# Late input projection reordered: Q and K chunks at the head of stages 1 and 2, with new PSUM banks for their products and transposes

A Trainium2 kernel in raw Bass, reviewed for correctness before it was run.

## The reference

~~~python
import math
import jax, jax.numpy as jnp
from jax import lax
import numpy as np
D_MODEL = 1024
BATCH = 1
SEQ = 1024
DEPTH = 1
HEAD_DIM = 64
N_HEADS_A = 8
WIDTH_A = N_HEADS_A * HEAD_DIM
DILATED_PATTERNS = ((128, 1), (512, 4), (2048, 16))
N_HEADS_B = 4
DIFF_DIM = HEAD_DIM
DIFF_V_DIM = 2 * DIFF_DIM
WIDTH_B = N_HEADS_B * DIFF_V_DIM
MIX_WIDTH = WIDTH_A + WIDTH_B
IN_PROJ_COLS = 3 * WIDTH_A + 3 * WIDTH_B
ROPE_THETA = 500000.0
ROT_DIM = HEAD_DIM // 4
BLOCK = 128
NORM_EPS = 1e-6
ATTN_SCALE = 1.0 / math.sqrt(HEAD_DIM)
PEER_HEADS = 8
N_KEYS = 128
N_EXPERTS = N_KEYS * N_KEYS
KEY_DIM = 128
PEER_TOPK = 16
TOKEN_CHUNK = 128
kernel_name = "hybrid_dilated_diffattn_peer"
def rms_norm(x, g):
    x32 = x.astype(jnp.float32)
    y = x32 * lax.rsqrt(jnp.mean(x32 * x32, axis=-1, keepdims=True) + NORM_EPS)
    return (y * g.astype(jnp.float32)).astype(x.dtype)
def rope_tables(seq_len):
    pos = jnp.arange(seq_len, dtype=jnp.float32)
    inv_freq = ROPE_THETA ** (-jnp.arange(0, ROT_DIM, 2, dtype=jnp.float32) / ROT_DIM)
    ang = pos[:, None] * inv_freq[None, :]
    return jnp.cos(ang), jnp.sin(ang)
def apply_partial_rope(x, cos, sin):
    half = ROT_DIM // 2
    shape = (x.shape[1],) + (1,) * (x.ndim - 3) + (half,)
    c = cos.reshape(shape).astype(x.dtype)
    s = sin.reshape(shape).astype(x.dtype)
    x1 = x[..., :half]
    x2 = x[..., half:ROT_DIM]
    return jnp.concatenate([x1 * c - x2 * s, x2 * c + x1 * s, x[..., ROT_DIM:]], axis=-1)
def dilated_branch(q, k, v, window, dilation):
    B, H, S, Dh = q.shape
    w_s = window // dilation
    assert w_s <= BLOCK
    chunk = dilation * BLOCK
    L_pad = -(-S // chunk) * chunk
    pad = ((0, 0), (0, 0), (0, L_pad - S), (0, 0))
    Ls = L_pad // dilation
    nb = Ls // BLOCK
    def to_blocks(a):
        a = jnp.pad(a, pad).reshape(B, H, Ls, dilation, Dh).transpose(0, 1, 3, 2, 4)
        return a.reshape(B, H, dilation, nb, BLOCK, Dh)
    def band(a):
        prev = jnp.pad(a, ((0, 0), (0, 0), (0, 0), (1, 0), (0, 0), (0, 0)))[:, :, :, :-1]
        return jnp.concatenate([prev, a], axis=4)
    qb = to_blocks(q)
    kb = band(to_blocks(k))
    vb = band(to_blocks(v))
    s = jnp.einsum('bhrnqd,bhrnkd->bhrnqk', qb, kb,
                   preferred_element_type=jnp.float32) * ATTN_SCALE
    qi = jnp.arange(BLOCK)[:, None]
    kj = jnp.arange(2 * BLOCK)[None, :]
    dist = qi + BLOCK - kj
    blk = jnp.arange(nb)[:, None, None]
    valid = (dist >= 0) & (dist <= w_s) & (blk * BLOCK + kj - BLOCK >= 0)
    s = jnp.where(valid, s, -jnp.inf)
    m = jnp.max(s, axis=-1, keepdims=True)
    p = jnp.exp(s - m)
    denom = jnp.sum(p, axis=-1)
    o = jnp.einsum('bhrnqk,bhrnkd->bhrnqd', p, vb) / denom[..., None]
    lse = m[..., 0] + jnp.log(denom)
    o = o.reshape(B, H, dilation, Ls, Dh).transpose(0, 1, 3, 2, 4).reshape(B, H, L_pad, Dh)[:, :, :S]
    lse = lse.reshape(B, H, dilation, Ls).transpose(0, 1, 3, 2).reshape(B, H, L_pad)[:, :, :S]
    return o, lse
def dilated_mixture(q, k, v):
    outs, lses = [], []
    for window, dilation in DILATED_PATTERNS:
        o, lse = dilated_branch(q, k, v, window, dilation)
        outs.append(o)
        lses.append(lse)
    o = jnp.stack(outs)
    w = jax.nn.softmax(jnp.stack(lses), axis=0)
    return jnp.sum(w[..., None] * o, axis=0)
def diff_attention(q, k, v, lam):
    B, H, _, S, dd = q.shape
    Dv = v.shape[-1]
    nq = S // BLOCK
    qb = q.reshape(B, H, 2, nq, BLOCK, dd).transpose(3, 0, 1, 2, 4, 5)
    starts = jnp.arange(nq, dtype=jnp.int32) * BLOCK
    kpos = jnp.arange(S, dtype=jnp.int32)
    def attend(args):
        qblk, start = args
        s = jnp.einsum('bhcqd,bhckd->bhcqk', qblk, k,
                       preferred_element_type=jnp.float32) * ATTN_SCALE
        causal = (start + jnp.arange(BLOCK, dtype=jnp.int32))[:, None] >= kpos[None, :]
        p = jax.nn.softmax(jnp.where(causal, s, -jnp.inf), axis=-1)
        a = p[:, :, 0] - lam * p[:, :, 1]
        return jnp.einsum('bhqk,bhkd->bhqd', a, v)
    o = lax.map(attend, (qb, starts))
    return o.transpose(1, 0, 3, 2, 4).reshape(B, S, H, Dv)
def peer_layer(x, w_q, sub_keys, u_table, v_table):
    B, S, D = x.shape
    T = B * S
    tok = x.reshape(T, D)
    q = (tok @ w_q).reshape(T, PEER_HEADS, 2, KEY_DIM)
    s = jnp.einsum('thcd,hckd->thck', q, sub_keys, preferred_element_type=jnp.float32)
    s1, i1 = lax.top_k(s[:, :, 0], PEER_TOPK)
    s2, i2 = lax.top_k(s[:, :, 1], PEER_TOPK)
    cand = (s1[..., :, None] + s2[..., None, :]).reshape(T, PEER_HEADS, PEER_TOPK * PEER_TOPK)
    top, pos = lax.top_k(cand, PEER_TOPK)
    e1 = jnp.take_along_axis(i1, pos // PEER_TOPK, axis=-1)
    e2 = jnp.take_along_axis(i2, pos % PEER_TOPK, axis=-1)
    idx = e1 * N_KEYS + e2
    gates = jax.nn.softmax(top, axis=-1)
    n_chunks = T // TOKEN_CHUNK
    def expert_chunk(args):
        xc, ic, gc = args
        u = u_table[ic]
        act = jax.nn.gelu(jnp.einsum('cd,chkd->chk', xc, u), approximate=False) * gc.astype(xc.dtype)
        v = v_table[ic]
        return jnp.einsum('chk,chkd->cd', act, v)
    out = lax.map(expert_chunk, (tok.reshape(n_chunks, TOKEN_CHUNK, D),
                                 idx.reshape(n_chunks, TOKEN_CHUNK, PEER_HEADS, PEER_TOPK),
                                 gates.reshape(n_chunks, TOKEN_CHUNK, PEER_HEADS, PEER_TOPK)))
    return out.reshape(B, S, D)
def setup_inputs(seed: int = 0) -> dict:
    key = jax.random.key(seed)
    ks = jax.random.split(key, 19)
    f32 = jnp.float32
    L = DEPTH
    def nrm(k, shape, scale):
        return jax.random.normal(k, shape, f32) * scale
    def gain(k, shape):
        return 1.0 + 0.02 * jax.random.normal(k, shape, f32)
    return {
        "x": jax.random.normal(ks[0], (BATCH, SEQ, D_MODEL), f32),
        "attn_norm_g": gain(ks[1], (L, D_MODEL)),
        "w_in": nrm(ks[2], (L, D_MODEL, IN_PROJ_COLS), D_MODEL ** -0.5),
        "q_norm_a": gain(ks[3], (L, HEAD_DIM)),
        "k_norm_a": gain(ks[4], (L, HEAD_DIM)),
        "out_norm_a": gain(ks[5], (L, WIDTH_A)),
        "q_norm_b": gain(ks[6], (L, DIFF_DIM)),
        "k_norm_b": gain(ks[7], (L, DIFF_DIM)),
        "lambda_q1": nrm(ks[8], (L, DIFF_DIM), 0.1),
        "lambda_k1": nrm(ks[9], (L, DIFF_DIM), 0.1),
        "lambda_q2": nrm(ks[10], (L, DIFF_DIM), 0.1),
        "lambda_k2": nrm(ks[11], (L, DIFF_DIM), 0.1),
        "out_norm_b": gain(ks[12], (L, WIDTH_B)),
        "w_out": nrm(ks[13], (L, MIX_WIDTH, D_MODEL), MIX_WIDTH ** -0.5),
        "ffn_norm_g": gain(ks[14], (L, D_MODEL)),
        "w_peer_q": nrm(ks[15], (L, D_MODEL, PEER_HEADS * 2 * KEY_DIM), D_MODEL ** -0.5),
        "peer_sub_keys": nrm(ks[16], (L, PEER_HEADS, 2, N_KEYS, KEY_DIM), KEY_DIM ** -0.5),
        "peer_u": nrm(ks[17], (L, N_EXPERTS, D_MODEL), D_MODEL ** -0.5),
        "peer_v": nrm(ks[18], (L, N_EXPERTS, D_MODEL), (PEER_HEADS * PEER_TOPK) ** -0.5),
    }
def reference(x, attn_norm_g, w_in, q_norm_a, k_norm_a, out_norm_a, q_norm_b, k_norm_b,
              lambda_q1, lambda_k1, lambda_q2, lambda_k2, out_norm_b, w_out,
              ffn_norm_g, w_peer_q, peer_sub_keys, peer_u, peer_v):
    B, S, D = x.shape
    cos, sin = rope_tables(S)
    h = x
    for l in range(DEPTH):
        xn = rms_norm(h, attn_norm_g[l])
        proj = xn @ w_in[l]
        qa, ka, va, qb, kb, vb = jnp.split(
            proj, np.cumsum([WIDTH_A, WIDTH_A, WIDTH_A, WIDTH_B, WIDTH_B])[:].tolist(), axis=-1)
        qa = apply_partial_rope(rms_norm(qa.reshape(B, S, N_HEADS_A, HEAD_DIM), q_norm_a[l]), cos, sin)
        ka = apply_partial_rope(rms_norm(ka.reshape(B, S, N_HEADS_A, HEAD_DIM), k_norm_a[l]), cos, sin)
        va = va.reshape(B, S, N_HEADS_A, HEAD_DIM)
        oa = dilated_mixture(qa.transpose(0, 2, 1, 3), ka.transpose(0, 2, 1, 3), va.transpose(0, 2, 1, 3))
        oa = rms_norm(oa.transpose(0, 2, 1, 3), out_norm_a[l].reshape(N_HEADS_A, HEAD_DIM))
        oa = oa.reshape(B, S, WIDTH_A).astype(x.dtype)
        lam_init = 0.8 - 0.6 * math.exp(-0.3 * l)
        lam = (jnp.exp(jnp.sum(lambda_q1[l].astype(jnp.float32) * lambda_k1[l].astype(jnp.float32)))
               - jnp.exp(jnp.sum(lambda_q2[l].astype(jnp.float32) * lambda_k2[l].astype(jnp.float32)))
               + lam_init)
        qb = apply_partial_rope(rms_norm(qb.reshape(B, S, N_HEADS_B, 2, DIFF_DIM), q_norm_b[l]), cos, sin)
        kb = apply_partial_rope(rms_norm(kb.reshape(B, S, N_HEADS_B, 2, DIFF_DIM), k_norm_b[l]), cos, sin)
        vb = vb.reshape(B, S, N_HEADS_B, DIFF_V_DIM).transpose(0, 2, 1, 3)
        ob = diff_attention(qb.transpose(0, 2, 3, 1, 4), kb.transpose(0, 2, 3, 1, 4), vb, lam)
        ob = rms_norm(ob, out_norm_b[l].reshape(N_HEADS_B, DIFF_V_DIM)) * (1.0 - lam_init)
        ob = ob.reshape(B, S, WIDTH_B).astype(x.dtype)
        h = h + jnp.concatenate([oa, ob], axis=-1) @ w_out[l]
        hn = rms_norm(h, ffn_norm_g[l])
        h = h + peer_layer(hn, w_peer_q[l], peer_sub_keys[l], peer_u[l], peer_v[l]).astype(x.dtype)
    return h.astype(x.dtype)
_drawn_inputs = setup_inputs
def setup_inputs(seed=0):
    import zlib
    import numpy as np
    out = dict(_drawn_inputs(seed))
    spreads = {}
    factors = {'q_norm_a': 4.501,
     'k_norm_a': 5.583,
     'out_norm_a': 16.509,
     'q_norm_b': 5.618,
     'k_norm_b': 6.036,
     'lambda_k1': 8.0,
     'lambda_q2': 8.0,
     'out_norm_b': 21.368,
     'ffn_norm_g': 30.651}
    for name, (base, spread) in spreads.items():
        noise = np.random.default_rng([zlib.crc32(name.encode()), seed]).standard_normal(out[name].shape)
        drawn = base * np.exp(spread * noise) if base else spread * noise
        out[name] = __import__('jax').numpy.asarray(drawn.astype(out[name].dtype))
    for name, factor in factors.items():
        out[name] = (out[name] * factor).astype(out[name].dtype)
    return out
~~~

## The kernel before

This version passed the check below.

Parts that the change does not touch are left out, as marked.

~~~python
import math
from contextlib import ExitStack
import numpy as np
import concourse.bass as bass
from concourse import mybir
F32 = mybir.dt.float32
U32 = mybir.dt.uint32
BF16 = mybir.dt.bfloat16
ALU = mybir.AluOpType
ACT = mybir.ActivationFunctionType
AX_X = mybir.AxisListType.X
P = 128
SEQ, D = 1024, 1024
TILES = SEQ // P
KC = D // P
HD = 64
HEADS_A, HEADS_B = 8, 4
MAPS = HEADS_A + 2 * HEADS_B
PATTERNS = ((128, 1), (512, 4), (2048, 16))
COLS = 512
ROT = HD // 4
HALF = ROT // 2
SCALE = 1.0 / math.sqrt(HD)
EPS = 1e-6
LAM_INIT = 0.8 - 0.6 * math.exp(0.0)
PH, NK, TOPK = 8, 128, 16
PICKS = PH * TOPK
NEG = -1e30
MASK_W = 2 * SEQ - P
SLOTS = 64
LAG = 24
ROWS_STEP = 38
OFFSET = 5
ROWS_AT = ROWS_STEP + OFFSET
STRETCHED = 4
LAST_STAGE = TILES
NARROW = 3
IN_PSUM = 2
GROUPS = PICKS // TOPK
RU, RV = 5, 6
RW = 4
RD = 6
PAIR = 2
TOKS = P // PAIR
CUT = 256
PIECES = D // CUT
PRE_SLOTS = 18
EARLY = 3
Q_CHUNKS, K_CHUNKS, V_CHUNKS = (0, 1, 6, 7), (2, 3, 8, 9), (4, 5, 10, 11)
EARLY_ORDER = Q_CHUNKS + K_CHUNKS + V_CHUNKS
LATE_ORDER = V_CHUNKS[0:2] + Q_CHUNKS + V_CHUNKS[2:4] + K_CHUNKS
LOAD_CHUNKS = EARLY_ORDER + EARLY_ORDER + LATE_ORDER
TILE_GROUPS = ((0,), (1, 2), (3, 4, 5, 6, 7))
SLOTS_0 = tuple(OFFSET + s for s in (17, 18, 26, 33, 34, 35, 37, 38, 40, 41, 43, 44, 46, 47, 49, 50, 51, 52, 53, 54, 55, 56, 57, 58))
SLOTS_12 = tuple(range(OFFSET, OFFSET + 60, 2))
X_PLACES = ((-1, 0), (-1, 7), (-1, 10), (0, 63), (1, 0), (1, 1), (1, 2), (1, 3))
RX, RY = 5, 3
def lin(e, s):
    return e * SLOTS + s if e >= 0 else s - PRE_SLOTS
def slot_of(t, k):
    return k + (min(k // 2, OFFSET) if t >= STRETCHED else OFFSET)
class Unit:
    def __init__(self, n, tile, chunk, load, place):
        self.n, self.tile, self.chunk, self.load, self.place = n, tile, chunk, load, place
        self.is_v = chunk in V_CHUNKS
        self.is_q = chunk in Q_CHUNKS
        self.part = (V_CHUNKS if self.is_v else Q_CHUNKS if self.is_q else K_CHUNKS).index(chunk)
        self.gain = 2 * (self.part // 2) + (0 if self.is_q else 1)
        e, s = place
        self.slot = lin(e, s)
        self.pause = 1 if e == 0 and s < OFFSET + 20 else 0
        if e < 0:
            self.bank = (("acc", 0), ("acc", 1), ("O", 0))[n % 3]
        elif e == 0 and s < OFFSET + 30:
            self.bank = "acc", n % 2
        elif e == 0:
            self.bank = "O", 0
        elif s < OFFSET + 20:
            self.bank = ("S", "T")[(s - OFFSET) // 2 % 2], 1
        else:
            self.bank = "O", 0
def list_units():
    places = [(-1, s) for s in range(3, 15)] + [(0, s) for s in SLOTS_0] + [(e, s) for e in (1, 2) for s in SLOTS_12]
    units = []
    for load, chunk in enumerate(LOAD_CHUNKS):
        for tile in TILE_GROUPS[load // len(EARLY_ORDER)]:
            units.append(Unit(len(units), tile, chunk, load, places[len(units)]))
    turned = stored = 0
    for u in units:
        u.before = max((o.n for o in units[:u.n] if o.bank == u.bank), default=None)
        u.turn = u.store = None
        if not u.is_v:
            u.turn, turned = turned, turned + 1
        if u.is_q and u.tile:
            u.store, stored = stored, stored + 1
        u.first = all(o.load != u.load for o in units[:u.n])
        u.last = all(o.load != u.load for o in units[u.n + 1:])
    return units
UNITS = list_units()
UNIT_AT = {u.slot: u for u in UNITS}
LOADS = len(LOAD_CHUNKS)
MID_LOAD = len(EARLY_ORDER)
LATE_LOAD = min(u.load for u in UNITS if u.tile >= EARLY)
LATE_UNIT = min(u.n for u in UNITS if u.tile >= EARLY)
LAST_OF_LOAD = {u.load: u for u in UNITS if u.last}
TURNS = sum(not u.is_v for u in UNITS)
def rows_at(e, s):
    return divmod(max(lin(e, s) + SLOTS - ROWS_AT, 0), SLOTS)
MOVE_PICK = PICKS * IN_PSUM + 2 * (SLOTS + OFFSET + 1 - ROWS_AT)
def step_at(t, s):
    for k in range(SLOTS - OFFSET):
        if slot_of(t, k) == s:
            return k
    return None
def x_at(e, s, back):
    found = [t for t, place in enumerate(X_PLACES) if lin(*place) == lin(e, s) - back]
    return found[0] if found else None
def turned_x_at(e, s):
# ... lines 119 to 129 left out
def turns_of(tile):
    return 1 + max(u.turn for u in UNITS if u.tile == tile and not u.is_v)
def stores_of(tile):
    return 1 + max(u.store for u in UNITS if u.tile == tile and u.is_q)
def products_of(tile):
    return 1 + max(u.n for u in UNITS if u.tile == tile)
def w_out_chunks(t):
    return KC if 0 < t < EARLY else 0
def w_chunks(t):
    return 2 * PH + w_out_chunks(t)
def w_first(t):
    return sum(w_chunks(i) for i in range(t))
# ... lines 142 to 146 left out
W_LIST = [(t, i) for t in range(TILES) for i in range(w_chunks(t))]
# ... lines 148 to 159 left out
def hybrid_layer(nc, x, attn_norm_g, w_in, q_norm_a, k_norm_a, out_norm_a, q_norm_b, k_norm_b,
# ... lines 161 to 164 left out
    with ctx:
        def sb(name, shape, dt=F32):
            return ctx.enter_context(nc.sbuf_tensor(name, shape, dt))
        def sem(name):
            return ctx.enter_context(nc.semaphore(name))
        def signal(name, per_tile, unit=1):
            return Signal(sem(name), per_tile, unit)
        q_dram = nc.dram_tensor("q_scratch", [TILES, P, KC * P], F32, kind="Internal").ap()
        ident = sb("ident", [P, P])
        KT = sb("KT", [P, KC, SEQ])
        V = sb("V", [P, TILES, D])
        keysT = sb("keysT", [P, 2 * PH, NK])
        gain_o = sb("gain_o", [P, KC])
        gain_f = sb("gain_f", [P, KC])
        neg_lam = sb("neg_lam", [P, 1])
        BIG = 34624
# ... lines 181 to 194 left out
        S = carve(2 * SEQ).rearrange("p (b n) -> p b n", b=2)
        turned = carve(KC * P).rearrange("p (k n) -> p k n", k=KC)
        QT_flat = carve(KC * P)
        QT = QT_flat.rearrange("p (k n) -> p k n", k=KC)
# ... lines 199 to 205 left out
        cand = carve(2 * PICKS)
        top_c = carve(2 * PICKS).rearrange("p (h c n) -> p h c n", h=PH, c=2)
        top_s = carve(PICKS).rearrange("p (h n) -> p h n", h=PH)
        idx_c = carve(2 * PICKS).bitcast(U32).rearrange("p (h c n) -> p h c n", h=PH, c=2)
        pos = carve(PICKS).bitcast(U32)
        gate = carve(2 * PICKS).rearrange("p (b n) -> p b n", b=2)
# ... lines 212 to 229 left out
        rms_x = w_out_flat[:, 8080:8088]
        key_raw = V[:, 3:5, :].rearrange("p t n -> p (t n)").rearrange("p (g n) -> p g n", g=2 * PH)
        lam_in = V[:, 5, 0:256].rearrange("p (c n) -> p c n", c=4)
        lam_pr = V[:, 5, 256:384].rearrange("p (c n) -> p c n", c=2)
# ... lines 234 to 241 left out
        sin = w_out_flat[:, 7488:7552].rearrange("p (t n) -> p t n", t=TILES)
        q_stage = w_out_flat[:, 7552:8064].rearrange("p (r k n) -> p r k n", r=2, k=2)
        LATE_MASK = SEQ - EARLY * P
        raw = mask_a[:, 0:512].rearrange("p (r n) -> p r n", r=2)
        rope = mask_a[:, 512:640].rearrange("p (c g n) -> p c g n", c=4, g=4)
        squares = mask_f[:, 0:256]
        mean_u = mask_f[:, 256:264].rearrange("p (r n) -> p r n", r=2)
        rms_u = mask_f[:, 264:272].rearrange("p (r n) -> p r n", r=2)
        def xnT(t):
            return xnT_late[:, t - EARLY] if t >= EARLY else KT[:, :, (5 + t) * P:(6 + t) * P]
        cut = S[:, 0, 0:2 * NK]
        cand2 = S[:, 0, 2 * NK:4 * NK]
        hot = S[:, 1, 0:512].rearrange("p (c n j) -> p c n j", c=2, n=TOPK)
        halves = S[:, 1, 512:544].bitcast(U32).rearrange("p (c n) -> p c n", c=2)
        expert = S[:, 1, 544:576].rearrange("p (c n) -> p c n", c=2)
        psum = ctx.enter_context(nc.psum_tensor("psum", [P, 8, COLS], F32))
        pS, pAcc, pT = (psum[:, i:i + 2, :] for i in (0, 4, 6))
        pO_a, pO_b = psum[:, 3, :], psum[:, 2, :]
        pS_row = pS.rearrange("p b n -> p (b n)")
        hn_ps = psum[:, 1:3, :].rearrange("p b n -> p (b n)")
        def keys_bank(half):
            return psum[:, 2 - 2 * half:4 - 2 * half, :].rearrange("p b (k n) -> p (b k) n", n=P)
        def unit_bank(u):
            return pO_a if u.bank[0] == "O" else {"S": pS, "acc": pAcc, "T": pT}[u.bank[0]][:, u.bank[1], :]
        def score_bank(t, m, c):
            return pS[:, m % 2 if t == 0 else 0, 0:min(reach(t) - c * COLS, COLS)]
        def out_bank(t, n):
            return pO_a if t >= NARROW and n else pS[:, n, :]
        def key_bank(t, h):
            return pO_a if t >= NARROW and h % 2 else pS[:, h % 2, :]
        pT8 = pT.rearrange("p b (k n) -> p (b k) n", n=P)
        ident_in = sem("ident_in")
        keys_in = sem("keys_in")
        gain_in = sem("gain_in")
        lam_loaded = sem("lam_loaded")
        consts_in = sem("consts_in")
        w_in_in = [sem(f"w_in_in{r}") for r in range(RX)]
        w_mid_in = [sem(f"w_mid_in{r}") for r in range(RY)]
        w_late_in = [sem(f"w_late_in{k}") for k in range(4)]
        x_in = [sem(f"x_in{t}") for t in range(TILES)]
        q_stored = [sem(f"q_stored{r}") for r in range(2)]
        masks_late = sem("masks_late")
        consts_b = sem("consts_b")
        w_out_first = sem("w_out_first")
        w_out_in = sem("w_out_in")
        qt_loaded = signal("qt_loaded", 1, 16)
        x2_loaded = signal("x2_loaded", 1, 16)
        h_added = signal("h_added", 1)
        y_stored = signal("y_stored", 1, 16)
# ... lines 291 to 311 left out
        unit_turned = sem("unit_turned")
        turn_kept = sem("turn_kept")
        s_ready = sem("s_ready")
        s_masked = sem("s_masked")
# ... lines 316 to 321 left out
        o_ready = signal("o_ready", HEADS_A + HEADS_B)
        o_read = signal("o_read", 1)
        o_mean = signal("o_mean", 1)
        o_root = signal("o_root", 1)
# ... lines 326 to 336 left out
        w_used = sem("w_used")
        qp_kept = signal("qp_kept", PH // 2)
        sc_ready = signal("sc_ready", PH)
        selected = signal("selected", PH)
        idx_ready = signal("idx_ready", PH)
        gate_shifted = signal("gate_shifted", 2)
        gate_exp = signal("gate_exp", 2)
# ... lines 344 to 385 left out
        def _(sp):
# ... lines 387 to 393 left out
            def load_w_in(l):
                chunk = LOAD_CHUNKS[l]
                if l >= RX:
                    sp.wait_ge(proj_ready, LAST_OF_LOAD[l - RX].n + 1)
                sp.dma_start(w_in_ring[:, l % RX], w_in[:, chunk * CUT:(chunk + 1) * CUT].rearrange("(k p) n -> p k n", p=P))\
                  .then_inc(w_in_in[l % RX], 16)
            def load_w_mid(l):
                chunk, r = LOAD_CHUNKS[l], (l - MID_LOAD) % RY
                if l >= MID_LOAD + RY:
                    sp.wait_ge(proj_ready, LAST_OF_LOAD[l - RY].n + 1)
                sp.dma_start(w_in_mid[:, r], w_in[:, chunk * CUT:(chunk + 1) * CUT].rearrange("(k p) n -> p k n", p=P))\
                  .then_inc(w_mid_in[r], 16)
            def load_w_late(l, kq):
# ... lines 407 to 426 left out
            def store_q(u):
                sp.wait_ge(turn_kept, u.turn + 1)
                sp.dma_start(q_dram[u.tile, :, 2 * u.part * P:2 * (u.part + 1) * P],
                             q_stage[:, u.store % 2].rearrange("p k n -> p (k n)")).then_inc(q_stored[u.store % 2], 16)
# ... lines 431 to 446 left out
            def load_late_rest():
                sp.wait_ge(proj_kept, len(UNITS))
                sp.wait_ge(turn_kept, TURNS)
                sp.dma_start(mask_a[:, 0:LATE_MASK], c_mask_a[:, 0:LATE_MASK]).then_inc(masks_late, 16)
                sp.dma_start(mask_b[:, 0:LATE_MASK], c_mask_b[:, 0:LATE_MASK]).then_inc(masks_late, 16)
# ... lines 452 to 466 left out
            for e, tf in stages():
                for s in slots(e):
# ... lines 469 to 488 left out
                    u = unit_at(e, s, 3)
                    if u and u.store is not None:
                        store_q(u)
                    u = product_at(e, s)
# ... lines 493 to 504 left out
                    if ty >= 0 and r == LAG // 2:
                        sp.wait_ge(y_ready.sem, y_ready.at(ty, 1))
                        sp.dma_start(rows(out, ty), hn[:, ty % 2, :]).then_inc(y_stored.sem, 16)
                    if e >= 1 and tf is not None and s == LAG // 2 + 2:
                        load_x2(tf)
                    if tf is not None and tf + 1 < TILES and s == ROWS_AT + LAG // 2 + 2:
                        load_qt(tf + 1)
            sp.wait_ge(y_stored.sem, y_stored.at(TILES - 1, 1))
        @block.gpsimd
        def _(pool):
# ... lines 515 to 535 left out
            for g in range(SEQ + LAG):
                if g < SEQ:
                    gather_u(g)
                if g >= LAG:
                    gather_v(g - LAG)
        @block.tensor
        def _(pe):
            def turn_x(t):
# ... lines 544 to 548 left out
                if t == EARLY:
                    pe.wait_ge(qp_kept.sem, qp_kept.at(0, PH // 2))
                for k in range(KC):
                    last = nc.tensor.transpose(pT8[:, k, :], V[:, t, k * P:(k + 1) * P], ident[:, :])
                last.then_inc(xn_turned, 1)
            def turn_keys(half):
                if half == 0:
                    pe.wait_ge(ident_in, 16)
                    pe.wait_ge(keys_in, 16)
                for g in range(PH):
                    last = nc.tensor.transpose(keys_bank(half)[:, g, :], key_raw[:, half * PH + g, :], ident[:, :])
                last.then_inc(keys_turned, 1)
            def project(u):
                bank = unit_bank(u)
                late, mid = u.load >= LATE_LOAD, MID_LOAD <= u.load < LATE_LOAD
                pe.wait_ge(xnT_ready, u.tile + 1)
                if u.first and mid:
                    pe.wait_ge(w_mid_in[(u.load - MID_LOAD) % RY], 16 * ((u.load - MID_LOAD) // RY + 1))
                elif u.first and not late:
                    pe.wait_ge(w_in_in[u.load % RX], 16 * (u.load // RX + 1))
                if u.bank == ("O", 0) and u.place[0] < 0:
                    pe.wait_ge(keys_kept, 2)
                if u.before is not None:
                    pe.wait_ge(proj_kept, u.before + 1)
                if u.bank[0] == "S":
                    pe.wait_ge(selected.sem, selected.at(u.place[0] - 1, PH))
                if u.bank[0] == "T":
                    pe.wait_ge(qp_kept.sem, qp_kept.at(u.place[0] - 1, PH // 2))
                if u.bank[0] == "O" and u.place[0] >= 0:
                    pe.wait_ge(o_read.sem, o_read.at(u.place[0], 1))
                for k in range(KC):
                    if late and u.first and k % 2 == 0:
                        pe.wait_ge(w_late_in[k // 2], 16 * (u.load - LATE_LOAD + 1))
                    w = w_in_late[:, k, :] if late else w_in_mid[:, (u.load - MID_LOAD) % RY, k, :] if mid else w_in_ring[:, u.load % RX, k, :]
                    last = nc.tensor.matmul(bank[:, 0:CUT], xnT(u.tile)[:, k, :], w,
                                            start=(k == 0), stop=(k == KC - 1), skip_group_check=True)
                    if late and u.last and k % 2 and k < KC - 1:
                        last.then_inc(late_used, 1)
                last.then_inc(proj_ready, 1)
            def turn_unit(u):
                pe.wait_ge(rotated, u.turn + 1)
                if u.turn:
                    pe.wait_ge(turn_kept, u.turn)
                else:
                    pe.wait_ge(keys_kept, 2)
                if u.place[0] == 0:
                    pe.wait_ge(o_read.sem, o_read.at(0, 1))
                for k in range(2):
                    last = nc.tensor.transpose(pO_b[:, k * P:(k + 1) * P],
                                               raw[:, u.turn % 2, k * P:(k + 1) * P], ident[:, :])
                last.then_inc(unit_turned, 1)
            def bank_free(e, k, *banks):
                s = slot_of(e, k)
                done = [u.n for u in UNITS if u.bank in banks and u.slot < lin(e, s)]
                if done:
                    pe.wait_ge(proj_kept, max(done) + 1)
                turns = [u.turn for u in UNITS if not u.is_v and u.slot + u.pause + 3 < lin(e, s)]
                if ("O", 1) in banks and turns:
                    pe.wait_ge(turn_kept, max(turns) + 1)
            def scores(t, m, c):
                if m == 0 and c == 0:
                    pe.wait_ge(turn_kept, turns_of(t))
                    if t:
                        pe.wait_ge(qt_loaded.sem, qt_loaded.at(t - 1, 1))
                        pe.wait_ge(selected.sem, selected.at(t - 1, PH))
                    else:
                        pe.wait_ge(xnT_ready, EARLY)
                        pe.wait_ge(keys_kept, 2)
                elif t:
                    pe.wait_ge(s_masked, part(t, m, c))
                elif m > 1:
                    pe.wait_ge(s_masked, m - 1)
                pair, half = m // 2, slice(m % 2 * HD, (m % 2 + 1) * HD)
                n, w = c * COLS, min(COLS, reach(t) - c * COLS)
                nc.tensor.matmul(score_bank(t, m, c), QT[half, pair, :], KT[half, pair, n:n + w], start=True, stop=True)\
                  .then_inc(s_ready, 1)
            def turn_p(t, a):
# ... lines 626 to 633 left out
                elif t:
                    pe.wait_ge(qp_kept.sem, qp_kept.at(t - 1, PH // 2))
                    pe.wait_ge(xnT_ready, TILES)
                for k in range(t + 1):
                    last = nc.tensor.transpose(pT8[:, k, :], src[:, k * P:(k + 1) * P], ident[:, :])
                last.then_inc(p_turned.sem, 1)
            def times_v(t, a):
                pe.wait_ge(pT_ready.sem, pT_ready.at(t, a + 1))
                if a == 0:
                    pe.wait_ge(proj_kept, products_of(t))
                    bank_free(t, 2, ("O", 0), ("O", 1))
                if a == 0 and t:
                    pe.wait_ge(o_read.sem, o_read.at(t - 1, 1))
                if a == HEADS_A and t >= NARROW:
                    pe.wait_ge(o_a_read, t - NARROW + 1)
                if a < HEADS_A:
                    dst, c0, w = pO_a[:, a * HD:(a + 1) * HD], a * HD, HD
                else:
                    b = a - HEADS_A
                    dst, c0, w = (pO_a if t >= NARROW else pO_b)[:, b * P:(b + 1) * P], COLS + b * P, P
                for k in range(t + 1):
                    last = nc.tensor.matmul(dst, turned[:, k, :], V[:, k, c0:c0 + w], start=(k == 0), stop=(k == t))
                last.then_inc(o_ready.sem, 1)
            def turn_o(t):
                pe.wait_ge(o_normed.sem, o_normed.at(t, 1))
                bank_free(t, 19, ("T", 1))
                for k in range(KC):
                    last = nc.tensor.transpose(pT8[:, k, :], S[:, 0, k * P:(k + 1) * P], ident[:, :])
                last.then_inc(o_turned.sem, 1)
            def out_proj(t, k):
                if k == 0:
                    pe.wait_ge(oT_ready.sem, oT_ready.at(t, 1))
                    bank_free(t, 21, ("S", 1))
                    if t == 0:
                        pe.wait_ge(w_out_first, 16)
                    if t == EARLY:
                        pe.wait_ge(w_out_in, 16)
                m = w_first(t) + k
                if w_out_chunks(t):
                    pe.wait_ge(w_loaded[m % RW], 16 * (m // RW + 1))
                w = w_flat[:, m % RW] if w_out_chunks(t) else w_out_sb[:, k, :] if t else w_out_rows[:, k, :]
                for n in range(2):
                    last = nc.tensor.matmul(out_bank(t, n), turned[:, k, :], w[:, n * COLS:(n + 1) * COLS],
                                            start=(k == 0), stop=(k == KC - 1))
                if w_out_chunks(t):
                    last.then_inc(w_used, 1)
                elif k == KC - 1:
                    last.then_inc(out_ready, 1)
            def spread_gain(t):
                if t == 0:
                    pe.wait_ge(consts_b, 16 * 6)
                pe.wait_ge(oT_ready.sem, oT_ready.at(t, 1))
                for k in range(KC):
                    last = nc.tensor.transpose(pT8[:, k, :], gain_f[:, k:k + 1].to_broadcast((P, P)), ident[:, :])
                last.then_inc(gain_spread.sem, 1)
            def turn_hn(t):
                pe.wait_ge(hn_ready.sem, hn_ready.at(t, 1))
                for k in range(KC):
                    last = nc.tensor.transpose(pT8[:, k, :], hn[:, t % 2, k * P:(k + 1) * P], ident[:, :])
                last.then_inc(hn_turned.sem, 1)
            def expert_query(t, j, kp):
# ... lines 695 to 701 left out
                for i in range(4):
                    for k in range(2):
                        last = nc.tensor.matmul(pT[:, j % 2, i * P:(i + 1) * P], w_ring[:, m % RW, k, i * P:(i + 1) * P],
                                                turned[:, 2 * kp + k, :], start=(kp == 0 and i == 0 and k == 0),
                                                stop=(kp == 3 and k == 1), skip_group_check=True)
                last.then_inc(w_used, 1)
            def key_scores(t, h):
# ... lines 709 to 712 left out
                if h >= 2:
                    pe.wait_ge(selected.sem, selected.at(t, h - 1))
                for c in range(2):
                    last = nc.tensor.matmul(key_bank(t, h)[:, c * P:(c + 1) * P], qp[:, 2 * (h % 2) + c, :],
                                            keysT[:, 2 * h + c, :], start=True, stop=True)
                last.then_inc(sc_ready.sem, 1)
            def add_rows(g):
# ... lines 720 to 722 left out
                elif p == 0:
                    bank_free(0, 30, ("acc", 0), ("acc", 1))
                if p == 0:
                    pe.wait_ge(h_ready.sem, h_ready.at(t, 1))
                    for n in range(2):
                        last = nc.tensor.matmul(pAcc[:, n, :], ident[:, :], h[:, n * COLS:(n + 1) * COLS],
                                                start=True, stop=False, skip_group_check=True)
                    last.then_inc(h_added.sem, 1)
# ... lines 731 to 733 left out
                for n in range(2):
                    for c in range(PAIR):
                        last = nc.tensor.matmul(pAcc[half_rows(c), n, :], sel[:, (g + c) % RD, :],
                                                v_ring[:, (g + c) % RV, n * COLS:(n + 1) * COLS],
                                                start=False, stop=(p == PICKS - PAIR), skip_group_check=True)
                        if n == 1:
                            last.then_inc(v_used.sem, 1)
            def front(t, s, third):
                if third == 0:
                    if s < MAPS:
                        scores(t, s, 0)
                    if 21 <= s < 25:
                        out_proj(t, 2 * (s - 21))
                    if 27 <= s < 27 + 3 * PH and (s - 27) % 6 < 4:
                        expert_query(t, (s - 27) // 6, (s - 27) % 6)
                if third == 1:
# ... lines 750 to 753 left out
                    if 21 <= s < 25:
                        out_proj(t, 2 * (s - 21) + 1)
                    if 31 <= s < 31 + 3 * PH and (s - 31) % 3 == 0:
                        key_scores(t, (s - 31) // 3)
                if third == 2:
# ... lines 759 to 770 left out
            for e, tf in stages():
                for s in slots(e):
# ... lines 773 to 776 left out
                    for third in range(3):
                        if k is not None:
                            front(tf, k, third)
                        if third == 1:
                            g = v_pick(re, PAIR * r)
                            if g is not None:
                                add_rows(g)
                            u = product_at(e, s)
                            if u:
                                project(u)
                            u = unit_at(e, s, 3)
                            if u and not u.is_v:
                                turn_unit(u)
                    t = turned_x_at(e, s)
                    if t is not None:
                        turn_x(t)
                    if e < 0 and s == 0:
                        turn_keys(1)
        @block.scalar
        def _(act_e):
# ... lines 797 to 809 left out
            def norm_x(t):
# ... lines 811 to 815 left out
                e.wait_ge(x_rms, t + 1)
                e.activation(V[:, t, :], V[:, t, :], ACT.Copy, scale=rms_x[:, t:t + 1]).then_inc(xn_ready, 1)
            def keep_keys(half):
                e.wait_ge(keys_turned, half + 1)
                e.activation(keysT[:, half * PH:(half + 1) * PH, :], keys_bank(half), ACT.Copy).then_inc(keys_kept, 1)
            def exp_lam():
                e.wait_ge(lam_step, 2)
                e.activation(lam_s, lam_s, ACT.Exp).then_inc(lam_exp, 1)
            def square_unit(u):
                e.wait_ge(proj_ready, u.n + 1)
                for h in range(4):
                    last = e.activation(squares[:, h * HD:(h + 1) * HD], unit_bank(u)[:, h * HD:(h + 1) * HD], ACT.Square,
                                        scale=SCALE, accum_out=mean_u[:, u.turn % 2, h:h + 1])
                last.then_inc(squared, 1)
                e.wait_ge(squared, u.turn + 1)
                e.activation(rms_u[:, u.turn % 2], mean_u[:, u.turn % 2], ACT.Sqrt, bias=eps).then_inc(unit_root, 1)
            def keep_unit(u):
                bank = unit_bank(u)
                if u.is_v:
                    e.wait_ge(proj_ready, u.n + 1)
                    last = e.activation(V[:, u.tile, u.part * CUT:(u.part + 1) * CUT], bank[:, 0:CUT], ACT.Copy)
                else:
                    e.wait_ge(unit_rms, u.turn + 1)
                    if u.turn >= 2:
                        e.wait_ge(unit_turned, u.turn - 1)
                    for h in range(4):
                        last = e.activation(raw[:, u.turn % 2, h * HD:(h + 1) * HD], bank[:, h * HD:(h + 1) * HD],
                                            ACT.Copy, scale=rms_u[:, u.turn % 2, h:h + 1])
                last.then_inc(proj_kept, 1)
            def keep_turn(u):
                e.wait_ge(unit_turned, u.turn + 1)
                blocks = slice(2 * u.part, 2 * u.part + 2)
                if u.store is not None:
                    if u.store >= 2:
                        e.wait_ge(q_stored[u.store % 2], 16 * (u.store // 2))
                    dst = q_stage[:, u.store % 2]
                elif u.is_q:
                    dst = QT[:, blocks, :]
                else:
                    dst = KT[:, blocks, u.tile * P:(u.tile + 1) * P]
                e.activation(dst, pO_b[:, 0:CUT].rearrange("p (k n) -> p k n", k=2), ACT.Copy)\
                 .then_inc(turn_kept, 1)
            def make_sel(g):
                t, p = divmod(g, PICKS)
                q, c = divmod(p, PAIR)
                if g == 0:
                    e.wait_ge(folded_ready, 1)
                if p % TOPK == 0:
                    e.wait_ge(act_ready.sem, g // TOPK + 1)
                if g >= RD:
                    e.wait_ge(v_used.sem, g - RD + 1)
                e.activation(sel[:, g % RD, :], folded, ACT.Copy, scale=act[:, t % 2, c, q:q + 1])\
                 .then_inc(sel_ready.sem, 1)
            def gelu(j):
                t, k = divmod(j, GROUPS)
                group = dot[:, t % 2, k * TOPK:(k + 1) * TOPK]
                e.wait_ge(u_used.sem, (j + 1) * TOPK)
                e.activation(group, group, ACT.Gelu).then_inc(gelu_done.sem, 1)
            def exp_scores(t, m):
                e.wait_ge(s_masked, part(t, m + 1, 0))
                if m == 0 and t:
                    e.wait_ge(o_read.sem, o_read.at(t - 1, 1))
                buf = m % 2 if m < HEADS_A else buffers_b((m - HEADS_A) // 2)[m % 2]
                row_ = S[:, buf, 0:reach(t)]
                e.activation(row_, row_, ACT.Exp, bias=neg_max[:, m:m + 1], scale=-1.0,
                             accum_out=den[:, m:m + 1]).then_inc(p_ready.sem, 1)
            def keep_pT(t, a):
# ... lines 883 to 885 left out
                elif t:
                    e.wait_ge(w_used, w_first(t))
                e.activation(turned[:, 0:t + 1, :], pT8[:, 0:t + 1, :], ACT.Copy).then_inc(pT_ready.sem, 1)
            def move_hn(t):
                e.wait_ge(hn_ready.sem, hn_ready.at(t, 1))
                if t > IN_PSUM:
                    e.wait_ge(u_used.sem, u_used.at(t, 0))
                else:
                    e.wait_ge(selected.sem, selected.at(t, PH))
                    e.wait_ge(turn_kept, TURNS)
                e.activation(hn_ps, hn[:, t % 2, :], ACT.Copy).then_inc(hn_moved, 1)
            def front_early(t, s):
                if s == 0 and t == IN_PSUM + 1:
# ... lines 899 to 917 left out
            def front_late(t, s):
# ... lines 919 to 924 left out
                if s == 26:
                    e.wait_ge(hn_turned.sem, hn_turned.at(t, 1))
                    wait_out(e, t)
                    e.activation(turned, pT8, ACT.Copy).then_inc(hnT_ready.sem, 1)
                if 30 <= s < 30 + 3 * PH and (s - 30) % 6 == 0:
                    j = (s - 30) // 6
                    e.wait_ge(w_used, w_first(t) + w_out_chunks(t) + 4 * (j + 1))
                    if j:
                        e.wait_ge(sc_ready.sem, sc_ready.at(t, 2 * j))
                    elif t:
                        e.wait_ge(sc_ready.sem, sc_ready.at(t - 1, PH))
                    e.activation(qp, pT[:, j % 2, :].rearrange("p (i n) -> p i n", i=4), ACT.Copy).then_inc(qp_kept.sem, 1)
            for stage, tf in stages():
                for s in slots(stage):
                    re, r = rows_at(stage, s)
                    for p in (2 * r + 2, 2 * r + 3):
                        g = v_pick(re, p)
                        if g is not None:
                            make_sel(g)
                    k = None if tf is None else step_at(tf, s)
                    if k is not None:
                        front_early(tf, k)
                    u = unit_at(stage, s, 1)
# ... lines 948 to 950 left out
                    if r % 8 == 0 and 0 <= j < TILES * GROUPS:
                        gelu(j)
                    if k is not None:
                        front_late(tf, k)
                    u = unit_at(stage, s, 0)
                    if u and not u.is_v:
                        square_unit(u)
                    u = unit_at(stage, s, 3)
                    if u and not u.is_v:
                        keep_turn(u)
                    t = x_at(stage, s, 0)
                    if t is not None:
                        norm_x(t)
                    if stage < 0 and s == 0:
# ... lines 965 to 972 left out
        def _(dve):
# ... lines 974 to 991 left out
            def norm_unit(u):
                dve.wait_ge(unit_root, u.turn + 1)
                v.reciprocal(rms_u[:, u.turn % 2], rms_u[:, u.turn % 2]).then_inc(unit_rms, 1)
            def rotate_unit(u):
                dve.wait_ge(proj_kept, u.n + 1)
                g = raw[:, u.turn % 2].rearrange("p (g n) -> p g n", n=HD)
                st(v.tensor_tensor(g, g, gain_qk[:, u.gain:u.gain + 1, :].to_broadcast((P, 4, HD)), ALU.mult))
                x1, x2 = g[:, :, 0:HALF], g[:, :, HALF:ROT]
# ... lines 1000 to 1050 left out
            def read_o(t):
# ... lines 1052 to 1058 left out
                v.tensor_tensor(O_b, (pO_b if t < NARROW else pO_a).rearrange("p (h n) -> p h n", n=P),
                                wide(inv_den[:, HEADS_A:HEADS_A + HEADS_B], P), ALU.mult).then_inc(o_read.sem, 1)
            def square_o(t):
                dve.wait_ge(o_read.sem, o_read.at(t, 1))
                if t < NARROW:
                    st(v.tensor_tensor(O2, O, O, ALU.mult))
# ... lines 1065 to 1103 left out
            def select_part(t, h, c):
# ... lines 1105 to 1108 left out
                if c == 1:
                    last.then_inc(selected.sem, 1)
                    dve.wait_ge(selected.sem, selected.at(t, h + 1))
            def select_pairs(t, h):
                st(v.tensor_tensor(cand.rearrange("p (i j) -> p i j", i=TOPK),
# ... lines 1114 to 1269 left out
NAMES = ("x", "attn_norm_g", "w_in", "q_norm_a", "k_norm_a", "out_norm_a", "q_norm_b", "k_norm_b",
         "lambda_q1", "lambda_k1", "lambda_q2", "lambda_k2", "out_norm_b", "w_out", "ffn_norm_g",
         "w_peer_q", "peer_sub_keys", "peer_u", "peer_v")
def kernel(**inputs):
# ... lines 1274 to 1278 left out
    for name, a in named:
        arrays[f"in_{name}"] = a
        args.append(nc.dram_tensor(f"in_{name}", a.shape, mybir.dt.from_np(a.dtype), kind="ExternalInput").ap())
    args.append(nc.dram_tensor("out_h", (SEQ, D), F32, kind="ExternalOutput").ap())
# ... lines 1283 to 1286 left out
~~~

## The change

For tiles 3 to 7 the projection now runs the Q chunks first in stage 1 and the K chunks first in stage 2, with the V chunks filling the second part of each stage. Q and K units need a transpose bank while attention still accumulates in `pO_b`, so their early transposes move to the second score bank, which tiles 1 and 2 leave idle until `out_proj`. The early products then all go to `("T", 1)`. The waits in `project`, `turn_unit` and `out_proj` are adjusted to match the new banks.

~~~diff
--- before.py
+++ after.py
@@ -47,9 +47,9 @@
 PRE_SLOTS = 18
 EARLY = 3
 Q_CHUNKS, K_CHUNKS, V_CHUNKS = (0, 1, 6, 7), (2, 3, 8, 9), (4, 5, 10, 11)
 EARLY_ORDER = Q_CHUNKS + K_CHUNKS + V_CHUNKS
-LATE_ORDER = V_CHUNKS[0:2] + Q_CHUNKS + V_CHUNKS[2:4] + K_CHUNKS
+LATE_ORDER = Q_CHUNKS + V_CHUNKS[0:2] + K_CHUNKS + V_CHUNKS[2:4]
 LOAD_CHUNKS = EARLY_ORDER + EARLY_ORDER + LATE_ORDER
 TILE_GROUPS = ((0,), (1, 2), (3, 4, 5, 6, 7))
 SLOTS_0 = tuple(OFFSET + s for s in (17, 18, 26, 33, 34, 35, 37, 38, 40, 41, 43, 44, 46, 47, 49, 50, 51, 52, 53, 54, 55, 56, 57, 58))
 SLOTS_12 = tuple(range(OFFSET, OFFSET + 60, 2))
@@ -67,17 +67,18 @@
         self.part = (V_CHUNKS if self.is_v else Q_CHUNKS if self.is_q else K_CHUNKS).index(chunk)
         self.gain = 2 * (self.part // 2) + (0 if self.is_q else 1)
         e, s = place
         self.slot = lin(e, s)
+        self.turn_bank = "S" if e > 0 and s + 3 < OFFSET + 20 else "O"
         self.pause = 1 if e == 0 and s < OFFSET + 20 else 0
         if e < 0:
             self.bank = (("acc", 0), ("acc", 1), ("O", 0))[n % 3]
         elif e == 0 and s < OFFSET + 30:
             self.bank = "acc", n % 2
         elif e == 0:
             self.bank = "O", 0
         elif s < OFFSET + 20:
-            self.bank = ("S", "T")[(s - OFFSET) // 2 % 2], 1
+            self.bank = "T", 1
         else:
             self.bank = "O", 0
 def list_units():
     places = [(-1, s) for s in range(3, 15)] + [(0, s) for s in SLOTS_0] + [(e, s) for e in (1, 2) for s in SLOTS_12]
@@ -262,8 +263,10 @@
         def keys_bank(half):
             return psum[:, 2 - 2 * half:4 - 2 * half, :].rearrange("p b (k n) -> p (b k) n", n=P)
         def unit_bank(u):
             return pO_a if u.bank[0] == "O" else {"S": pS, "acc": pAcc, "T": pT}[u.bank[0]][:, u.bank[1], :]
+        def turn_bank(u):
+            return pS[:, 1, :] if u.turn_bank == "S" else pO_b
         def score_bank(t, m, c):
             return pS[:, m % 2 if t == 0 else 0, 0:min(reach(t) - c * COLS, COLS)]
         def out_bank(t, n):
             return pO_a if t >= NARROW and n else pS[:, n, :]
@@ -569,10 +572,8 @@
                 if u.bank == ("O", 0) and u.place[0] < 0:
                     pe.wait_ge(keys_kept, 2)
                 if u.before is not None:
                     pe.wait_ge(proj_kept, u.before + 1)
-                if u.bank[0] == "S":
-                    pe.wait_ge(selected.sem, selected.at(u.place[0] - 1, PH))
                 if u.bank[0] == "T":
                     pe.wait_ge(qp_kept.sem, qp_kept.at(u.place[0] - 1, PH // 2))
                 if u.bank[0] == "O" and u.place[0] >= 0:
                     pe.wait_ge(o_read.sem, o_read.at(u.place[0], 1))
@@ -590,12 +591,12 @@
                 if u.turn:
                     pe.wait_ge(turn_kept, u.turn)
                 else:
                     pe.wait_ge(keys_kept, 2)
-                if u.place[0] == 0:
-                    pe.wait_ge(o_read.sem, o_read.at(0, 1))
+                if u.place[0] >= 0 and u.turn_bank == "O":
+                    pe.wait_ge(o_read.sem, o_read.at(u.place[0], 1))
                 for k in range(2):
-                    last = nc.tensor.transpose(pO_b[:, k * P:(k + 1) * P],
+                    last = nc.tensor.transpose(turn_bank(u)[:, k * P:(k + 1) * P],
                                                raw[:, u.turn % 2, k * P:(k + 1) * P], ident[:, :])
                 last.then_inc(unit_turned, 1)
             def bank_free(e, k, *banks):
                 s = slot_of(e, k)
@@ -662,9 +663,11 @@
                 last.then_inc(o_turned.sem, 1)
             def out_proj(t, k):
                 if k == 0:
                     pe.wait_ge(oT_ready.sem, oT_ready.at(t, 1))
-                    bank_free(t, 21, ("S", 1))
+                    turns = [u.turn for u in UNITS if not u.is_v and u.place[0] == t and u.turn_bank == "S"]
+                    if turns:
+                        pe.wait_ge(turn_kept, max(turns) + 1)
                     if t == 0:
                         pe.wait_ge(w_out_first, 16)
                     if t == EARLY:
                         pe.wait_ge(w_out_in, 16)
@@ -852,9 +855,9 @@
                 elif u.is_q:
                     dst = QT[:, blocks, :]
                 else:
                     dst = KT[:, blocks, u.tile * P:(u.tile + 1) * P]
-                e.activation(dst, pO_b[:, 0:CUT].rearrange("p (k n) -> p k n", k=2), ACT.Copy)\
+                e.activation(dst, turn_bank(u)[:, 0:CUT].rearrange("p (k n) -> p k n", k=2), ACT.Copy)\
                  .then_inc(turn_kept, 1)
             def make_sel(g):
                 t, p = divmod(g, PICKS)
                 q, c = divmod(p, PAIR)
~~~

## The check

The check is the build for the chip, then a run in the instruction-level simulator with its race detector on. The run must end, and the outputs must be finite and agree with the reference within bounds. The ways it can end:

A. it passes
B. a data race: two accesses to the same memory (SBUF, PSUM or DRAM) that nothing orders, a PSUM bank conflict among them
C. a semaphore race: a wait that different increments can meet, or an increment or clear that is not ordered with a wait and can change what the wait sees
D. deadlock or hang: instructions wait on each other for ever, whether the build finds the cycle, the simulator stops, or the run times out
E. NaN or inf turns up in an output or on the way
F. wrong values: finite, but they differ from the reference by more than the check allows
G. a read of memory that was never written or still holds another tile's data, or an access out of bounds
H. the build refuses the kernel: no space, an operand or instruction that the hardware rules do not allow, or a check of the builder such as low-precision accumulation
I. the chip stops the program with an error

## The review, before the run

**Order and counts.** There are 12 + 24 + 60 = 96 units. Units 36–65 sit in stage 1 at slots 5, 7, …, 63, and units 66–95 in stage 2. The new order gives 20 Q then 10 V units, and then 20 K and 10 V. Q still precedes K, so `u.turn` and `u.store` keep their values. `turns_of`, `stores_of` and `products_of` are recomputed, and everything for tile 3 still ends before stage 3. `load_late_rest` waits on both `proj_kept` and `turn_kept`, so ending on V units is covered.

**PSUM bank 1 (`pS[:, 1, :]`) for transposes.** `turn_bank == "S"` holds for s = 5…21, so the turns fall in slots 8…24.
- The previous reader is DVE selecting from `key_bank(t-1, 7)`. PE has already waited for `selected.at(t - 1, PH)` in `scores(t, 0, 0)` at slot 5, so dropping that wait from `project` is safe.
- Scores of tiles 1 and 2 use only bank 0.
- Reuse between turns is held by `pe.wait_ge(turn_kept, u.turn)`.
- The next writer is `out_proj` at step 21, slot 26. It waits for the largest S turn plus one, and all those turns are issued by slot 24. Safe.

**PSUM bank 2 (`pO_b`).** The unit at slot 23 turns at slot 26 and now waits for `o_read.at(u.place[0], 1)`. `hn_ps` is filled only after `TURNS`. Safe.

**`raw`, `q_stage`, masks.** `raw` has two slots, guarded by `unit_turned`. `q_stage` is guarded by `q_stored`. The scratch lies in mask columns 0–639, the part `load_late_rest` fills only after the last unit. Safe.

**PSUM bank 7 (`pT[:, 1, :]`), the place that deserves the least trust.** `turn_x` writes all of `pT8`, banks 6 and 7. Tiles 4–7 are normalised at (1,0)…(1,3), so `turn_x(7)` falls just before the front starts at slot 5. Another engine then copies `pT8` into `xnT(7)` and raises `xnT_ready` to 8.

Before the change, slot 5 used `("S", 1)` and the first T unit came at slot 7. By then PE had passed `scores(1, 1, 0)`, which waits for `s_masked`. It had also, by the apparent one-step lag, passed `turn_p(1, 0)` with its explicit `pe.wait_ge(xnT_ready, TILES)`.

After the change, unit 36 at slot 5 already writes bank 7. Its waits, and those of the code ahead of it on PE, are these:
- `pe.wait_ge(xnT_ready, u.tile + 1)` with tile 3 asks for 4, not 8.
- `u.before` is None, because this is the first T unit.
- `qp_kept.at(0, 4)` covers only stage 0's query products.
- `w_late_in` covers the weights.
- `scores(1, 0, 0)` waits on `turn_kept`, `qt_loaded` and `selected` of stage 0, all older than the tile 7 copy.
- `add_rows` at this slot appears to concern old picks.

Even if `turn_x(7)` waits for the tile 6 copy, nothing makes PE wait for the tile 7 copy. The matmul into `bank[:, 0:CUT]` is therefore unordered with the read of `pT8[:, 4:6, :]`, the same columns of bank 7. The Trainium skill's PSUM page requires engines to be kept apart per bank and quadrant. This is both an overwrite of live data and a bank conflict. Stage 2 has no x tiles, so it is clean.

**Deadlock.** `turn_o` at slot 24 waits through `bank_free(t, 19, ("T", 1))` for unit 23's keep. That keep now needs the square, root and reciprocal chain through ACT and DVE. It looks feasible if `norm_unit` precedes DVE's wait for `o_turned`; the hidden DVE order leaves some doubt.

**Numerics and shapes.** The transposes still fill 256 columns of one bank, and the `keep_turn` shape is unchanged.

Chances: A 0.14, B 0.72, C 0.01, D 0.08, E 0.01, F 0.02, G 0.01, H 0.01, I 0.00.

Forecast: B.

## The result

The version failed with a data race.

~~~text
PsumBankConflict: PSUM bank conflict (core 0): PE WRITE(psum) and the earlier DVE READ(psum) both use PSUM bank 7, partitions 0-31, and nothing orders them: the earlier instruction is DVE instruction #607 and engine PE is only synchronized with DVE instructions through #598. Two engines may not access one 2048-byte PSUM bank within the same 32-partition quadrant at the same time, reads included and whether or not their bytes overlap (here partitions 0-127 on DVE and 0-127 on PE): the bank is one single-ported RAM per partition and the hardware does not arbitrate. On trn2 the NEFF runs to completion and NRT reports TRAINIUM_NC_ERROR_TYPE_PSUM_COLLISION (NRT_EXEC_COMPLETED_WITH_ERR, code 1004), a colliding read can return corrupted data and a colliding Activation or DVE write is mostly dropped; measured for every pairing of a PE write, an Activation read or write and a DVE read or write in one block, clean across quadrants and across banks. Order the two with a semaphore wait, or put them on different banks. (neuron-cc's scheduler fences such pairs, in a pass concourse does not run; Tile serializes the accesses to each PSUM bank.)
Prior Instruction I-22407 : DVE TensorTensor wait:S[xn_turned]>=8 out=[dt.float32@big_set+4096:[[34624, 128], [1, 1024]]] in=[dt.float32@psum_set+3072:[[4096, 128], [1, 1024]], dt.float32@big_set+8064:[[34624, 128], [1, 8], [0, 128]]] op=AluOpType.mult  update:S[xnT_ready]++1
Current Instruction I-9922 :  PE Matmult wait:S[w_late_in0]>=16 out=[dt.float32@psum_set+3584:[[4096, 128], [1, 256]]] in=[dt.float32@big_set+5120:[[34624, 128], [1, 256]], dt.float32@big_set:[[34624, 128], [1, 128]]] start_tensor_calc=True stop_tensor_calc=False tile_size=(128, 128) tile_position=(0, 0) 
~~~

## The repair

A later version passed the same check. Against the failing version:

~~~diff
--- before.py
+++ after.py
@@ -568,18 +568,19 @@
                 if u.first and mid:
                     pe.wait_ge(w_mid_in[(u.load - MID_LOAD) % RY], 16 * ((u.load - MID_LOAD) // RY + 1))
                 elif u.first and not late:
                     pe.wait_ge(w_in_in[u.load % RX], 16 * (u.load // RX + 1))
                 if u.bank == ("O", 0) and u.place[0] < 0:
                     pe.wait_ge(keys_kept, 2)
                 if u.before is not None:
                     pe.wait_ge(proj_kept, u.before + 1)
                 if u.bank[0] == "T":
+                    pe.wait_ge(xnT_ready, TILES)
                     pe.wait_ge(qp_kept.sem, qp_kept.at(u.place[0] - 1, PH // 2))
                 if u.bank[0] == "O" and u.place[0] >= 0:
                     pe.wait_ge(o_read.sem, o_read.at(u.place[0], 1))
                 for k in range(KC):
                     if late and u.first and k % 2 == 0:
                         pe.wait_ge(w_late_in[k // 2], 16 * (u.load - LATE_LOAD + 1))
                     w = w_in_late[:, k, :] if late else w_in_mid[:, (u.load - MID_LOAD) % RY, k, :] if mid else w_in_ring[:, u.load % RX, k, :]
                     last = nc.tensor.matmul(bank[:, 0:CUT], xnT(u.tile)[:, k, :], w,
                                             start=(k == 0), stop=(k == KC - 1), skip_group_check=True)
~~~

## Why

**The two instructions.** The DVE side is a `TensorTensor` multiply that waits for `xn_turned` 8. It reads 1024 columns from `psum_set+3072` and raises `xnT_ready`. Offset 3072 is 6 × 512, so it reads banks 6 and 7, which is all of `pT8`. Its output is at `big_set+4096`. The PE instruction reads `big_set+0` as a 128-column operand, which fits `xnT_late[:, 0]`, tile 3. At 1024 floats per tile, 4096 is then index 4, tile 7. This is the copy of tile 7's transposes into `xnT(7)`.

The PE side is a matmul with `start_tensor_calc=True`, so k = 0, and it waits for `w_late_in0` at 16, so it belongs to the first late load. It writes 256 columns from `psum_set+3584`, which is 7 × 512, the start of bank 7. That is `project` for unit 36: tile 3, place (1, 5).

**What the change did.** Before it, unit 36 took its bank from `self.bank = ("S", "T")[(s - OFFSET) // 2 % 2], 1`. Slot 5 gives index 0, so `("S", 1)`. The first use of `("T", 1)` was unit 37 at slot 7. The new line `self.bank = "T", 1` moves that first use to slot 5.

**Why no wait covers it.** These are the printed waits of `project` and `scores` that PE passes at slot 5:
- `pe.wait_ge(xnT_ready, u.tile + 1)` asks for 4, because the unit needs tile 3 as an operand. The release of bank 7 is value 8.
- `u.before` is None, since unit 36 is now the first unit in its bank, so it gives no wait.
- `w_late_in` covers only the weights.
- `qp_kept.at(0, 4)` covers only stage 0's query products.
- `scores(1, 0, 0)`, earlier in the slot, waits for `turn_kept`, `qt_loaded` and `selected.at(0, PH)`. None of them names the tile 7 copy.

The tool agrees: PE is synchronized with DVE only through #598, and the read is #607. The memory also truly overlaps. Columns 0–255 of bank 7 are `pT8[:, 4:6, :]`, which DVE may not yet have read.

**The repair.** It adds `pe.wait_ge(xnT_ready, TILES)` for units in bank T. TILES is 8, and the multiply that waits for `xn_turned` 8 and raises `xnT_ready` supplies the eighth increment. So the matmul starts only after the read is complete. This cures the fault: it orders the two accesses with the semaphore that the reader itself raises. Later T units find it already met, so they lose nothing. The passing run shows that it makes no cycle.

**What has no part in it.** The `turn_bank` field and function, the new `o_read` condition in `turn_unit`, the `turns` wait in `out_proj` and the changed `keep_turn` source are all unchanged by the repair, which passes. The removed `selected` wait in `project` does not matter either: `scores(1, 0, 0)` performs the same wait just before, and the conflict still arose. `LATE_ORDER` only changes which chunk unit 36 multiplies, not its bank or tile.

**Not settled.** The first lines of `turn_x`, the DVE copy, the first branch of `turn_p` and part of `add_rows` are left out. So it is not shown which instruction #598 is. Nor is it shown which wait ordered the slot 7 use before the change; the `s_masked` waits of `scores(1, 1, 0)` and `scores(1, 2, 0)` and `turn_p`'s own `xnT_ready, TILES` wait are candidates.

## On a chip

Yes, if the timing lets them meet: the Trainium skill's PSUM page says two engines on one bank and quadrant at once raise `PSUM_COLLISION`, and that colliding reads mostly return wrong data. Even without a simultaneous access, a matmul that came first would overwrite columns DVE had yet to read and spoil tile 7's normalised input, as the addresses in the message show. How often the two would meet on a chip is not shown.

## The review in hindsight

The review was right, down to the pair of accesses; it left the reading engine unnamed. The deciding step was to ask who last used bank 7 before its new first writer, and then to read the wait as a number: "`pe.wait_ge(xnT_ready, u.tile + 1)` with tile 3 asks for 4, not 8." It also went through the other waits on PE's path at slot 5, instead of trusting that one of them implied the copy.

One slip is in the deadlock paragraph: "unit 23's keep" means the unit at slot 23, which in stage 1 is unit 36 + (23 − 5) / 2 = 45. The doubt voiced there did not come true, since the repaired version keeps that chain and passes.

## What to carry to other kernels

When a change moves the first use of a PSUM bank earlier, list the last access to the bank by each other engine, reads included, and find the wait that covers its completion. A wait for an operand on the right semaphore is not by itself a release of the bank: compare the number it waits for with the number the last reader raises. A "previous user" field that is None for the first user of a bank leaves the hand-over from other kinds of use to a separate wait. An order that held only because other waits came first in the code can vanish when the access moves up by a slot.
